# A change to a kernel

A Trainium2 kernel in raw Bass. Each change is traced through the code before it is run; then its result is given, and at the end why.

## The inputs

From the reference program:

~~~python
D_MODEL = 2048
BATCH = 1
SEQ = 256
DEPTH = 1
HEAD_DIM = 128
N_HEADS = D_MODEL // HEAD_DIM
N_FOX_HEADS = N_HEADS // 2
N_NSA_HEADS = N_HEADS - N_FOX_HEADS
NSA_GROUP = 4
NSA_KV_HEADS = N_NSA_HEADS // NSA_GROUP
D_MIX = (N_FOX_HEADS + N_NSA_HEADS) * HEAD_DIM
CMP_BLOCK = 32
CMP_STRIDE = 16
SLC_BLOCK = 64
SLC_TOPK = 16
WINDOW = 512
Q_BLOCK = 128
D_FF = -(-8 * D_MODEL // (3 * 256)) * 256
RMS_EPS = 1e-6
NEG_INF = -1e30
FORCE_SCORE = 1e9
FOX_W = N_FOX_HEADS * HEAD_DIM
NSA_W = N_NSA_HEADS * HEAD_DIM
KV_W = NSA_KV_HEADS * HEAD_DIM
IN_SPLITS = (FOX_W, FOX_W, FOX_W, N_FOX_HEADS, NSA_W, KV_W, KV_W, KV_W, KV_W, KV_W, KV_W, 3 * N_NSA_HEADS)
IN_WIDTH = sum(IN_SPLITS)
N_ATTN_HEADS = 8
ATTN_WIDTH = N_ATTN_HEADS * HEAD_DIM
N_CONV_GROUPS = 8
CONV_CH = N_CONV_GROUPS * HEAD_DIM
MIX_WIDTH = ATTN_WIDTH + CONV_CH
IN_COLS = 3 * ATTN_WIDTH + 2 * CONV_CH
CONV_K = 31
MOBA_BLOCK = 256
MOBA_TOPK = 3
Q_CHUNK = 128
N_MOD = 6
LN_EPS = 1e-5
NEG_INF_2 = -1e30
def setup_inputs(seed=0):
    out = dict(first_inputs(seed))
    for name, value in second_inputs(seed + 1).items():
        if name != "x":
            out[name + "_2"] = value
    return out
def setup_inputs(seed=0):
    import zlib
    import numpy as np
    out = dict(_drawn_inputs(seed))
    spreads = {}
    factors = {'attn_norm': 4.545,
     'fox_q_norm': 8.0,
     'fox_k_norm': 8.0,
     'nsa_q_norm': 8.0,
     'cmp_k_norm': 8.0,
     'slc_k_norm': 8.0,
     'win_k_norm': 8.0,
     'cmp_pos_k': 28.553,
     'cmp_pos_v': 7.786,
     'ffn_norm': 3.858,
     'mix_pre_g_2': 8.0,
     'mix_post_g_2': 181.127,
     'conv_b_2': 57.04,
     'conv_ln_g_2': 171.843,
     'conv_ln_b_2': 179.377,
     'ffn_pre_g_2': 182.105,
     'ffn_post_g_2': 200.0}
    for name, (base, spread) in spreads.items():
        noise = np.random.default_rng([zlib.crc32(name.encode()), seed]).standard_normal(out[name].shape)
        drawn = base * np.exp(spread * noise) if base else spread * noise
        out[name] = __import__('jax').numpy.asarray(drawn.astype(out[name].dtype))
    for name, factor in factors.items():
        out[name] = (out[name] * factor).astype(out[name].dtype)
    return out
~~~

## The kernel

This version passes the check below. Parts that the changes do not touch are left out, as marked.

~~~python
def build_two_blocks(nc, io, out):
    import concourse.bass as bass
    from concourse import mybir
    from contextlib import ExitStack
    import itertools
    F32, F32R = mybir.dt.float32, mybir.dt.float32r
    ACT = mybir.ActivationFunctionType
    ALU = mybir.AluOpType
    AX = mybir.AxisListType
    P = 128
    T, D = io["x"].shape[1], io["x"].shape[2]
    TT = T // P
# ... lines 13 to 18 left out
    CW = 512
# ... lines 20 to 38 left out
    def chunk(w, n0, st, prev=None, k0=0, nu=NU, n_step=0, ada=None, **more):
        c = dict(w=w, n0=n0, n_step=n_step, st=st, prev=prev, k0=k0, nu=nu, C=pos["C"], U=pos["U"],
                 R=pos["R"], ada=None, keep=pending.pop() if pending else None, **more)
        if ada is not None and ada["half"] == 1:
            pending.append(dict(kind=ada["kind"], dst=ada["dst"], row=ada["row"]))
# ... lines 44 to 61 left out
    prev = None
# ... lines 63 to 65 left out
        prev = cons
# ... lines 67 to 80 left out
    def ada_pair(kind, col, dst, step=0, n=1):
# ... lines 82 to 86 left out
        return [dict(kind=kind, col=col, dst=dst, blk=b, row=i, half=h, step=step) for h in range(2)]
    def out_pairs(w, dst, prev, ada, first):
        got = []
        for p in range(2):
            a = ada[p] or [None, None]
            for h in range(2):
# ... lines 93 to 96 left out
                prev = ("add", dst, n, *(("sum", 1) if dst == "x" else ("gated_copy", 3)))
        return got, prev
    HELD = 4
    S_OUT1, prev = out_pairs("w_out", "x", None,
                             [ada_pair("row", 4 * CW * 2, 0), ada_pair("row", 4 * CW * 2 + CW, CW)], "mix1")
    LAST_OUT1 = prev
    def ffn(tag, dst, ada_list, f, prev=None):
# ... lines 104 to 108 left out
        for g, n in enumerate(groups):
            def pair(j, trips, prev):
# ... lines 111 to 113 left out
                elif al:
                    blocks = [al.pop(0) for _ in range(min(trips, len(al)))]
# ... lines 116 to 124 left out
                if trips > 1:
                    for k, m in (("C", 2), ("U", 2 * NU), ("R", 2 * NU)):
                        pos[k] += m * (trips - 1)
                    if a[0]:
                        pos["A"] += 8 * (trips - 1)
                        pending[0]["row"] += trips - 1
                        pending[0]["dst"] += (trips - 1) * (4 if a[0]["kind"] == "col" else CW)
# ... lines 132 to 137 left out
            while j < n:
# ... lines 139 to 142 left out
                if trips > 1:
                    body, _ = pair(j, trips, nxt)
                    steps.append(dict(loop=trips, body=body))
                else:
                    body, _ = pair(j, 1, nxt)
# ... lines 148 to 152 left out
            for p in range(2):
# ... lines 154 to 157 left out
                for h in range(2):
# ... lines 159 to 161 left out
                    how = ("copy" if dst == "y" and g == 0 else "part", None)
                    if g == len(groups) - 1:
                        how = ("sum", 2) if dst == "x" else ("gated_sum", 5)
                    prev = ("add", dst, m, *how)
# ... lines 166 to 169 left out
    S_FFN1, LAST_FFN1 = ffn("", "x", col_blocks, 0, LAST_OUT1)
# ... lines 171 to 173 left out
    MOD_AT = next(c for c in S_FFN1 if "loop" not in c and c["ada"] and c["ada"]["row"] >= N_MOD)
# ... lines 175 to 179 left out
    prev = None
# ... lines 181 to 207 left out
        prev = cons
# ... lines 209 to 221 left out
    LAST_C = {"in1": C_IN1, "out1": S_OUT1[-1]["C"] + 1, "ffn1": S_FFN1[-1]["C"] + 1,
              "in2": S_IN2[-1]["C"] + 1, "out2": S_OUT2[-1]["C"] + 1, "ffn2": S_FFN2[-1]["C"] + 1}
    LAST_U = {"ffn1": S_FFN1[-1]["U"] + S_FFN1[-1]["nu"], "ffn2": S_FFN2[-1]["U"] + S_FFN2[-1]["nu"], "in1": U_IN1, "out2": S_OUT2[-1]["U"] + NU, "in2": S_IN2[-1]["U"] + NU}
    TAIL = S_FFN2[-1]
    assert TAIL["ada"] is None and TAIL["first"] is None
    BY_TILE = {S_FFN1[-1]["C"]: 1, S_OUT2[-1]["C"]: 2, TAIL["C"]: 3}
    HEADS = {S_IN1[0]["C"]: 0, S_IN2[0]["C"]: 2 * NU, S_FFN2[0]["C"]: 3 * NU}
    EARLY_HEAD = 3
    SQUARES = [(0, 0, q) for q in range(D // CW)]
# ... lines 231 to 233 left out
    SQ_AT = {key: n + 1 for n, key in enumerate(SQUARES)}
    TURNS = [c for _, c in IN1 if c[0] != "value"] + [c for _, c in IN2 if c[0] not in ("value", "keep_a")]
    NORMED = [c for _, c in IN1 if c[0] in ("normed", "kv")]
    consumer_of = {}
    def note(steps, last):
        for s in steps:
            for trip in range(s.get("loop", 1)):
                for c in s.get("body", [s]):
                    p = c["prev"]
                    C = c["C"] + 2 * trip
# ... lines 244 to 248 left out
    note(S_FFN1, LAST_FFN1)
# ... lines 250 to 253 left out
    for C in range(len(consumer_of)):
# ... lines 255 to 273 left out
    with top:
# ... lines 275 to 283 left out
        x_res = sb("x_res", [P, TT, D])
# ... lines 285 to 311 left out
        ident = sb("ident", [P, P])
# ... lines 313 to 409 left out
        y_acc = sb("y_acc", [P, TT, D], F32, Ds)
        gate_row2 = sb("gate_row2", [P, D], F32, Ds)
# ... lines 412 to 415 left out
        bank = [top.enter_context(nc.psum_tensor(f"bank{i}", [P, CW], F32)) for i in range(8)]
        def acc(C):
            return [bank[2 * (C % 2)], bank[2 * (C % 2) + 1]]
        TURN = [bank[4], bank[5]]
# ... lines 420 to 432 left out
        ss_act, ms_ready, std_ready, rstd_ready = (sem("ss_act"), sem("ms_ready"), sem("std_ready"),
# ... lines 434 to 436 left out
        y_gated, small_folded = sem("y_gated"), sem("small_folded")
# ... lines 438 to 478 left out
        def wait_read(eng, C, r=None):
            key, value = READ[C]
            eng.wait_ge(READ_SEM[key], at(value, r, 2))
# ... lines 482 to 500 left out
        def keep(eng, prev, t, put, done):
            kind = prev[0]
            src = TURN[t]
# ... lines 504 to 509 left out
            elif kind == "plain" and prev[1] == "kcvc":
                put(heads["kc"][:, :, cols_t], v(0, 2), 1.0)
                put(heads["vc"][:, :, cols_t], v(2, 4), 1.0).then_inc(done, 1)
            elif kind == "plain":
# ... lines 514 to 540 left out
        def _(sp):
            sp.dma_start(rows0[0:KD, :], ROWS0[0][0]).then_inc(gain_loaded, 16)
            for i, (n0, n1) in enumerate(zip(X_CUTS, X_CUTS[1:])):
                for t in range(TT):
                    sp.dma_start(x_res[:, t, n0:n1],
# ... lines 546 to 553 left out
            def load_params(i):
                for dst, src in params[3 * i:3 * i + 3]:
                    sp.dma_start(dst, src).then_inc(params_loaded, 16)
# ... lines 557 to 576 left out
            def load(c, r):
                for u in range(c["nu"]):
# ... lines 579 to 588 left out
                    ada_at = ADA_LATE if c is S_OUT2[0] else ADA_FIRST if c is S_FFN1[0] else ADA_AT
# ... lines 590 to 611 left out
            def load_out1(c, r):
# ... lines 613 to 616 left out
                elif c is S_OUT1[1]:
# ... lines 618 to 633 left out
            run(S_FFN1, sp, load)
# ... lines 635 to 638 left out
            sp.dma_start(gate_row2[:, :], io["ffn_post_g_2"][0].partition_broadcast(P)).then_inc(gate_loaded, 16)
            run(S_FFN2, sp, load)
            for h in range(2):
                sp.wait_ge(x_out, h + 1)
                sp.dma_start(out[0, 0:P, h * D // 2:(h + 1) * D // 2],
                             x_res[:, 0, h * D // 2:(h + 1) * D // 2]).then_inc(out_stored, 16)
            for n, (c0, c1) in enumerate(((0, 1024), (1024, 1536), (1536, D))):
                sp.wait_ge(x_out, 3 + n)
                sp.dma_start(out[0, P:T, c0:c1], x_res[:, 1, c0:c1]).then_inc(out_stored, 16)
            sp.wait_ge(out_stored, 16 * 5)
        @block.gpsimd
        def _(pool):
# ... lines 651 to 744 left out
                pool.wait_ge(ln_add, n + 1)
            for i in range(2, len(ROW_AT)):
                sum_row(i)
        @block.tensor
        def _(pe):
            pe.wait_ge(ident_made, 5)
            pe.wait_ge(gain_loaded, 16)
            pe.transpose(MISC[0][:, 0:KD], rows0[0:KD, :], ident[0:KD, 0:KD]).then_inc(gain_turned, 1)
            def turn_params():
                pe.wait_ge(gain_ready, 1)
                pe.wait_ge(params_loaded, 16 * N_PARAM)
                pe.transpose(MISC[0][:, 0:110], rows0[0:110, :], ident[0:110, 0:110])
                pe.transpose(MISC[0][:, 128:192], rows1[:, :], ident[0:64, 0:64])
                for g in range(CONV_G):
                    ins = pe.transpose(MISC[1][:, 32 * g:32 * g + CONV_K], conv_rows[:, g * P:(g + 1) * P],
                                       ident[0:CONV_K, 0:CONV_K])
                ins.then_inc(cols_turned, 1)
            def turn_x(i):
                j = i % NU
                if i < NU:
                    pe.wait_ge(x_loaded[j if j < 2 else j // 2 + 1], 32)
                else:
                    wait_read(pe, S_OUT1[j // 2]["C"])
                if i >= 2:
                    pe.wait_ge(act_hi_done, i - 1)
                    pe.wait_ge(act_lo_done, i - 1)
                for c in range(KPU):
                    k = KPU * j + c
                    for t in range(TT):
# ... lines 774 to 779 stand in the diff
                def after(u):
                    if u + 2 < NU:
                        turn_x(u + 2)
                gemm(c, None, lambda u: pe.wait_ge(act_hi_done, u + 1), after)
            def in1_gemm(c, r):
                if c is S_IN1[1]:
                    gemm(c, r, after=lambda u: turn_params() if u == 2 else None)
                elif c is S_IN1[3]:
                    gemm(c, r, after=small_gemm)
                elif c is S_IN1[SMALL_OUT + 2]:
                    gemm(c, r, after=lambda u: cum_gemm() if u == 6 else None)
                elif c is S_IN1[-2]:
                    gemm(c, r, after=key_blocks)
                elif c is S_IN1[-1]:
                    gemm(c, r, after=compressed_scores)
                else:
                    gemm(c, r)
            def out1_gemm(c, r):
                if c is S_OUT1[3]:
                    gemm(c, r, after=lambda u: turn_x(NU + u) if u < 6 else None)
                else:
                    gemm(c, r)
            def turn_raw(n, u):
                i = n * NU + u
                if u >= 2:
                    pe.wait_ge(full_ready, i - 2 * NU - 1)
                if u in (2, 3):
                    pe.wait_ge(act_hi_done, i - 1)
                if n == 3:
                    pe.wait_ge(x_new, TT * (KPU * u * P // CW + 1))
                for c in range(KPU):
                    k = KPU * u + c
                    for t in range(TT):
                        ins = pe.transpose(TURN[i % 2][:, (c * TT + t) * P:(c * TT + t + 1) * P],
                                           x_res[:, t, k * P:(k + 1) * P], ident[:, :])
                ins.then_inc(xn_turned, 1)
# ... lines 816 to 822 stand in the diff
                    for c_, t in itertools.product(range(KPU), range(TT)):
                        k = KPU * u + c_
                        ins = pe.matmul(TURN[u][:, (c_ * TT + t) * P:(c_ * TT + t + 1) * P],
                                        x_res[:, t, k * P:(k + 1) * P], ysb[:, 1, t * P:(t + 1) * P], start=True,
                                        stop=True)
                    ins.then_inc(xn_turned, 1)
                def after(u):
                    if u == 0:
                        pe.matmul(MISC[1][:, 0:T], ones[:, :], ysb[:, 1, 0:T], start=True, stop=True).then_inc(
                            rs_spread, 1)
                    if u + 2 < NU:
                        turn_raw(n, u + 2)
                gemm(c, None, lambda u: pe.wait_ge(act_hi_done, n * NU + u + 1), after)
            def small_gemm(u):
                if u == 0:
                    pe.wait_ge(ws_split, 1)
                    pe.wait_ge(cols_ready, 2)
                for kk in range(KPU):
                    k = KPU * u + kk
                    st = ws[:, k, :, :].rearrange("p s n -> p (s n)")
                    pe.matmul(MISC[0][0:2 * N_SMALL, 0:T], st, act_hi[:, k, :], start=(k == 0), stop=False)
                    ins = pe.matmul(MISC[0][0:2 * N_SMALL, 0:T], st, act_lo[:, k, :], start=False,
                                    stop=(k == KD - 1))
                if u == NU - 1:
                    ins.then_inc(small_mm, 1)
            def cum_gemm():
                pe.wait_ge(spread_made, 1)
                pe.wait_ge(small_out, 1)
# ... lines 851 to 857 left out
            def small_fold():
                pe.wait_ge(small_folded, 1)
                for t in range(TT):
                    for part in range(2):
                        ins = pe.matmul(MISC[0][:, t * N_SMALL:(t + 1) * N_SMALL],
                                        ysb[0:2 * N_SMALL, 0, t * P:(t + 1) * P],
                                        ident[0:2 * N_SMALL, part * N_SMALL:(part + 1) * N_SMALL],
                                        start=(part == 0), stop=(part == 1))
                ins.then_inc(small_mm, 1)
            def consume(prev, C, r):
                if prev is None or prev[0] in ("value", "keep_a", "add", "gate"):
                    return
                if prev[0] == "up":
# ... lines 871 to 874 left out
                    for t in range(TT):
                        for c in range(HPC):
                            ins = pe.transpose(TURN[t][:, c * P:(c + 1) * P], zsb[:, t, c * P:(c + 1) * P], ident[:, :])
# ... lines 878 to 888 left out
                for t in range(TT):
                    for c in range(k):
                        ins = pe.transpose(TURN[t][:, c * P:(c + 1) * P], ysb[:, t, c * P:(c + 1) * P], ident[:, :])
                ins.then_inc(turned, 1)
            def products(c, r, u, tiles):
                hi, lo = (act_hi, act_lo) if c["st"] == "act" else (mid_hi, mid_lo)
                A_, nu, U = acc(c["C"]), c["nu"], c["U"] + u
                s = U % SPLIT_SLOTS
                n = HEADS.get(c["C"])
                def part(a, w, stop=False):
                    for kk in range(KPU):
                        k = KPU * u + kk
                        for t in tiles:
                            ins = pe.matmul(A_[t][:, :], a[:, k, t * P:(t + 1) * P], w[:, s, kk, :],
# ... lines 903 to 912 left out
                for kk in range(KPU):
                    k = KPU * u + kk
                    for t in tiles:
                        h_, l_ = hi[:, k, t * P:(t + 1) * P], lo[:, k, t * P:(t + 1) * P]
                        pe.matmul(A_[t][:, :], h_, w_hi[:, s, kk, :], start=(k == 0), stop=False)
                        pe.matmul(A_[t][:, :], l_, w_hi[:, s, kk, :], start=False, stop=False)
                pe.wait_ge(lo_done, at(U + 1, r, 2 * nu))
                return part(hi, w_lo, stop=True)
            def gemm(c, r, before=lambda u: None, after=lambda u: None, units=None):
                C, nu = c["C"], c["nu"]
                by_tile = {TAIL["C"]: SPLIT_SLOTS}.get(C, 1) if C in BY_TILE else 0
                for u in units or range(nu):
# ... lines 925 to 940 left out
                    elif u == nu - by_tile:
# ... lines 942 to 968 left out
            def first_scores(j0):
                C = (C_IN1 if j0 == 0 else LAST_C["in2"])
# ... lines 971 to 976 left out
            def attend(j0, j1, probT, hook=lambda i: None):
                def turn(j):
# ... lines 979 to 981 left out
                    for c in range(3):
                        ins = pe.transpose(bank[j % 2][:, c * P:(c + 1) * P], prob_of(j)[:, c * P:(c + 1) * P],
                                           ident[:, :])
# ... lines 985 to 1010 left out
            def compress(c):
# ... lines 1012 to 1016 left out
                for j in range(c["nu"]):
                    U = c["U"] + j
# ... lines 1019 to 1027 left out
            def key_blocks(u):
# ... lines 1029 to 1033 left out
                if u == 6:
                    pe.wait_ge(kc_n, 1)
                    pe.transpose(MISC[1][:, 3 * HD:3 * HD + 64], kcn[:, :], ident[0:64, 0:64]).then_inc(kc_turned, 1)
# ... lines 1037 to 1057 left out
            def compressed(i):
                if i == 3:
                    pe.wait_ge(cmp_p, 1)
                    pe.wait_ge(vc_ready, 1)
                    for hh in range(2):
                        for t in range(TT):
                            src = cmp_prob[:, t * NSA_H + hh * 4:t * NSA_H + hh * 4 + 4, :].rearrange(
                                "p h n -> p (h n)")
                            ins = pe.transpose(MISC[0][:, (hh * TT + t) * P:(hh * TT + t + 1) * P], src, ident[:, :])
# ... lines 1067 to 1079 left out
            gemm(S_FFN1[0], None, lambda u: pe.wait_ge(act_lo_done, NU + u + 1),
                 lambda u: turn_x(NU + u + 4) if u in (2, 3) else None)
            run(S_FFN1[1:], pe, gemm)
# ... lines 1083 to 1104 left out
        def _(act):
# ... lines 1106 to 1110 left out
            def square(i, t, q, src):
                act.activation(ysb[:, 0, :], src, ACT.Square, accum_out=sq_sum[:, i, t, q:q + 1]).then_inc(ss_act, 1)
                act.wait_ge(ss_act, SQ_AT[i, t, q])
# ... lines 1114 to 1119 left out
            def last_square(prev, C, t):
                _, dst, q, how, i = prev
                if how == "gated_copy":
# ... lines 1123 to 1126 left out
                    square(i, t, q, acc(C - 1)[t][:, :])
                else:
                    if t == 0:
                        act.wait_ge(last_added, 1 if dst == "x" else 2)
                    else:
                        wait_read(act, C - 1)
                    d = x_res if dst == "x" else y_acc
                    square(i, t, q, d[:, t, q * CW:(q + 1) * CW])
            def first_split(c, n):
                def norm_hi(u):
# ... lines 1137 to 1141 left out
                    for cc in range(KPU):
                        k = KPU * u + cc
                        if u < 2:
                            ins = act.activation(act_hi[:, k, :], TURN[i % 2][:, cc * T:(cc + 1) * T], ACT.Identity,
# ... lines 1146 to 1156 left out
            def tile_hi(i):
                act.wait_ge(xn_turned, i + 1)
                for c in range(KPU):
                    k = KPU * (i % NU) + c
                    ins = act.activation(act_hi[:, k, :], TURN[i % 2][:, c * T:(c + 1) * T], ACT.Copy,
# ... lines 1162 to 1166 left out
            def in1_split(c, r):
# ... lines 1168 to 1170 left out
                def after(u):
# ... lines 1172 to 1177 left out
                    if c is S_IN1[0] and u in (5, 7) or c is S_IN1[1] and u in (0, 1):
                        q = {5: 0, 7: 1, 0: 2, 1: 3}[u]
                        act.wait_ge(x_loaded[q + 1], 32)
                        square(0, 0, q, x_res[:, 0, q * CW:(q + 1) * CW])
# ... lines 1182 to 1195 left out
                            blk_hi, 1)
                    if c is S_IN1[-2] and u == 4:
                        act.wait_ge(kc_summed, 1)
                        link(act.activation(kcn[:, :], MISC[1][0:64, 2 * HD:3 * HD], ACT.Square, accum_out=kc_ss[:, 0:1]))
                        act.activation(kc_ss[:, 1:2], kc_ss[:, 0:1], ACT.Sqrt, bias=consts[0:64, 0:1],
                                       scale=1.0 / HD).then_inc(kc_std, 1)
                split(c, r, before, after=after)
            def out1_split(c, r):
                split(c, r, after=lambda u: tile_hi(NU + u - 4) if c is S_OUT1[3] and u >= 4 else None)
            def ffn1_split(c):
                def after(u):
                    if u < 2:
                        tile_hi(NU + u + 4)
                    if u >= 6:
                        tile_hi(NU + u)
                    if u == 5:
                        root(1)
                        act.wait_ge(rstd_ready, 2)
                split(c, None, after=after)
            def pre(prev, C, r):
                if prev is None:
                    return
                A_, free = acc(C - 1), acc_free[(C - 1) % 2]
                kind = prev[0]
                if kind == "gate":
                    q = prev[1]
                    if q >= 1:
                        act.wait_ge(h_ready, at(2 * q, r, 2))
# ... lines 1224 to 1238 stand in the diff
                                             A_[t][:, :], ACT.Copy, scale=rstd[:, 0, t:t + 1] if prev[1] == "fv" else 1.0)
                        if t == TT - 1:
                            ins.then_inc(free, 1)
                elif kind == "keep_a":
                    if prev[1] >= 1:
                        act.wait_ge(glu_ready, 2 * prev[1])
                    for t in range(TT):
                        ins = act.activation(a_keep[:, t, :], A_[t][:, :], ACT.Copy)
                        if t == TT - 1:
                            ins.then_inc(free, 1)
                elif kind == "glu":
                    for t in range(TT):
                        act.activation(zsb[:, t, :], A_[t][:, :], ACT.Sigmoid).then_inc(glu_sig, 1)
                elif kind == "plain":
                    i = TURNS.index(prev)
                    if i >= 1:
                        act.wait_ge(turned, i)
                    for t in range(TT):
                        ins = act.activation(ysb[:, t, :], A_[t][:, :], ACT.Copy,
                                             scale=rstd[:, 0, t:t + 1] if prev[1] == "kcvc" else 1.0)
                        if t == TT - 1:
                            ins.then_inc(free, 1)
                elif kind in ("normed", "kv"):
                    k = HPC if kind == "normed" else NSA_G
                    m = NORMED.index(prev)
                    for t in range(TT):
                        if kind == "kv":
                            act.activation(vals["vs" if prev[1] == "ks" else "vw"][:, t, :, :].rearrange(
                                "p h d -> p (h d)"), A_[t][:, NSA_G * HD:], ACT.Copy, scale=rstd[:, 0, t:t + 1])
                        for h in range(k):
                            link(act.activation(zsb[:, t, h * HD:(h + 1) * HD], A_[t][:, h * HD:(h + 1) * HD],
                                                ACT.Square, scale=rstd[:, 0, t:t + 1],
                                                accum_out=head_ss[:, t * HPC + h:t * HPC + h + 1]))
                    if m >= 1:
# ... lines 1273 to 1278 stand in the diff
                if prev[0] == "up":
                    q = prev[1]
                    k0 = at(prev[2], r, 4)
                    for t in range(TT):
                        act.wait_ge(h_turned, at(2 * q + t + 1, r, 2))
                        act.activation(mid_hi[:, bass.ds(k0, 4), t * P:(t + 1) * P],
                                       TURN[t][:, :].rearrange("p (k t) -> p k t", t=P), ACT.Copy).then_inc(
                            mid_hi_done, 1)
                    return
                i = TURNS.index(prev)
                act.wait_ge(turned, i + 1)
                keep(act, prev, 0, lambda o, s, g: act.activation(o, s, ACT.Copy, scale=g), turn_out_a)
            def product(n):
                k, g = PRODUCTS[n]
                if n == 0 or g // 4 != PRODUCTS[n - 1][1] // 4:
                    act.wait_ge(turn_out_a, TURNS.index(("glu", g // 4)) + 1)
                    act.wait_ge(turn_out_d, TURNS.index(("glu", g // 4)) + 1)
                if n >= N_TMP:
                    act.wait_ge(conv_pool, adds_through(n - N_TMP))
                act.activation(conv_tmp[:, n % N_TMP, :], uT[:, g, k:k + T], ACT.Copy,
                               scale=conv_w_cols[:, g, k:k + 1]).then_inc(conv_prod, 1)
            def split(c, r, before=lambda u: None, units=None, after=lambda u: None):
                prods = list(c.get("products", []))
                for u in units or range(c["nu"]):
                    before(u)
                    R, U = c["R"] + u, c["U"] + u
                    if is_held(c, u):
                        act.wait_ge(held_loaded[u - (NU - HELD)], 16)
                    else:
                        act.wait_ge(raw_loaded[R % RAW_SLOTS], at(16 * (R // RAW_SLOTS + 1), r, 16 * 2 * c["nu"] // 4))
                    if U >= SPLIT_SLOTS:
                        act.wait_ge(parts_used, at(U - SPLIT_SLOTS + 1, r, 2 * c["nu"]))
                    act.activation(w_hi[:, U % SPLIT_SLOTS].rearrange("p k n -> p (k n)"),
                                   raw_of(c, u).rearrange("p k n -> p (k n)"), ACT.Copy).then_inc(hi_done, 1)
                    after(u)
                    for _ in range(-(-len(prods) // (c["nu"] - u))):
# ... lines 1315 to 1320 stand in the diff
                        for t in range(TT):
                            square(4, t, q, y_acc[:, t, q * CW:(q + 1) * CW])
                    if c is S_IN1[SMALL_OUT] and u == 6:
                        act.wait_ge(cols_ready, 2)
                        act.activation(c_act[:, :], cols[:, 64:64 + KD], ACT.Silu).then_inc(c_ready, 1)
                    if c is S_IN1[SMALL_OUT + 1] and u == 6:
                        act.wait_ge(lf_d, 1)
                        link(act.activation(lf[:, 2], lf[:, 1], ACT.Exp, scale=-1.0))
                        act.activation(lf[:, 3], lf[:, 2], ACT.Ln, bias=consts[:, 2:3]).then_inc(lf_a, 1)
                        act.activation(gate_e[:, :, :], small[:, :, FOX_H:], ACT.Exp, scale=-1.0).then_inc(gate_exp, 1)
                if u == c["nu"] - 1:
                    post(c["prev"], c["C"], r)
            def early_split(c, i, j1):
                if j1 - 3 <= i < j1 - 3 + EARLY:
                    split(c, None, units=[i - (j1 - 3)])
            def attend(j0, j1, probT, row_min, row_sum, hook=lambda i: None):
                for i in range(j0, j1 + 3):
                    if i < j1:
                        for t, c0, n in ((0, 0, P), (1, P, T)):
                            act.wait_ge(reduced, 2 * i + t + 1)
                            if i - j0 >= 2:
                                act.wait_ge(p_turned, i - 1)
                            act.activation(prob_of(i)[:, c0:c0 + n], cost_of(i)[:, c0:c0 + n], ACT.Exp,
                                           bias=row_min[:, i % 2, t:t + 1], scale=-1.0,
                                           accum_out=row_sum[:, i % 2, t:t + 1]).then_inc(exped, 1)
                    if j0 + 2 <= i < j1 + 2:
                        j = i - 2
                        act.wait_ge(p_turned, j + 1)
                        if j - j0 >= 2:
# ... lines 1350 to 1375 left out
            ffn1_split(S_FFN1[0])
            run(S_FFN1[1:], act, split)
# ... lines 1378 to 1419 left out
            for t in range(TT):
# ... lines 1421 to 1424 left out
                square(4, t, 3, y_acc[:, t, D - CW:D])
# ... lines 1426 to 1435 left out
        def _(dve):
# ... lines 1437 to 1441 left out
            def dot(t, q):
                cols_q = slice(q * CW, (q + 1) * CW)
                dve.tensor_tensor_reduce(zsb[:, 0, :], y_acc[:, t, cols_q], x_res[:, t, cols_q], 1.0, 0.0, ALU.mult,
                                         ALU.add, x_dot_y[:, t, q:q + 1]).then_inc(dot_done, 1)
                dve.wait_ge(dot_done, TT * q + t + 1)
            def mean_root(i):
                dve.wait_ge(ss_act, SQ_AT[i, 0 if i == 0 else TT - 1, D // CW - 1])
# ... lines 1449 to 1452 left out
            def first_split(c, n):
                def scale(u):
# ... lines 1455 to 1458 left out
                    for cc in range(KPU):
                        k = KPU * u + cc
                        if u < 2:
                            ins = dve.tensor_scalar(zsb[:, i % 2, cc * T:(cc + 1) * T],
                                                    TURN[i % 2][:, cc * T:(cc + 1) * T], norm_scale[:, n, k:k + 1],
                                                    None, ALU.mult)
                            continue
                        ins = dve.scalar_tensor_tensor(zsb[:, i % 2, cc * T:(cc + 1) * T],
                                                       TURN[i % 2][:, cc * T:(cc + 1) * T], norm_scale[:, n, k:k + 1],
# ... lines 1468 to 1479 left out
                for t in range(TT):
                    ins = dve.tensor_scalar(ysb[:, 1, t * P:(t + 1) * P], ident[:, :],
# ... lines 1482 to 1502 left out
            def tile_lo(i):
                dve.wait_ge(xn_turned, i + 1)
                dve.wait_ge(act_hi_done, i + 1)
                for c in range(KPU):
                    k = KPU * (i % NU) + c
                    ins = dve.scalar_tensor_tensor(act_lo[:, k, :], TURN[i % 2][:, c * T:(c + 1) * T],
# ... lines 1509 to 1533 left out
            def whole(kind):
                dst, tmp = ((kcn, vcn), (vcn, kcn))[kind]
                dve.wait_ge(parts_used, CMP[kind]["U"] + 4)
                link(dve.tensor_copy(tmp[:, :], MISC[1 - kind][0:64, HD:2 * HD]))
                return dve.tensor_tensor(dst[:, :], MISC[1 - kind][0:64, 0:HD], tmp[:, :], ALU.add)
            def in1_split(c, r):
# ... lines 1540 to 1542 left out
                def after(u):
                    if c is S_IN1[0] and u == 0:
                        tile_lo(u)
                    if c is S_IN1[0] and u in (5, 7) or c is S_IN1[1] and u in (0, 1):
                        q = {5: 0, 7: 1, 0: 2, 1: 3}[u]
                        x_q = x_res[:, 1, q * CW:(q + 1) * CW]
# ... lines 1549 to 1565 left out
                    if c is S_IN1[2] and u == 2:
                        link(dve.memset(pick[:, :, :], 0.0))
                        for g in range(NSA_G):
                            n0 = CMP_STRIDE * g
                            ins = dve.tensor_tensor(
                                pick[:, g, :].rearrange("p (q n) -> p q n", n=32)[:, :, 0:CMP_STRIDE],
                                ident[0:64, n0:n0 + CMP_STRIDE].unsqueeze(1).to_broadcast([64, 4, CMP_STRIDE]),
                                ident[0:64, 32 + n0:32 + n0 + CMP_STRIDE].unsqueeze(1).to_broadcast([64, 4, CMP_STRIDE]),
# ... lines 1574 to 1623 left out
            def pre(prev, C, r):
                if prev is None:
                    return
                A_, free = acc(C - 1), acc_free[(C - 1) % 2]
                kind = prev[0]
                if kind == "up":
                    q = prev[1]
                    dve.wait_ge(sig_ready, at(2 * q + 2, r, 2))
                    if q >= 1:
                        dve.wait_ge(h_turned, at(2 * q, r, 2))
                    for t in range(TT):
                        if q < FF // CW:
                            ins = dve.scalar_tensor_tensor(zsb[:, t, :], A_[t][:, :], rstd[:, 1, t:t + 1], ysb[:, t, :],
                                                           ALU.mult, ALU.mult)
                        else:
                            ins = dve.tensor_tensor(zsb[:, t, :], A_[t][:, :], ysb[:, t, :], ALU.mult)
                        ins.then_inc(h_ready, 1)
                    return
                if kind == "add":
                    _, dst, n, how, i = prev
                    d = x_res if dst == "x" else y_acc
                    cols_n = slice(n * CW, (n + 1) * CW)
                    for t in range(TT):
                        o = d[:, t, cols_n]
                        if how == "gated_copy":
                            dve.wait_ge(ss_act, SQ_AT[i, t, n])
                            ins = dve.tensor_tensor(o, A_[t][:, :], gate_row1[:, cols_n], ALU.mult)
                        elif how == "copy":
                            ins = dve.tensor_copy(o, A_[t][:, :])
                        else:
                            ins = dve.tensor_tensor(o, A_[t][:, :], o, ALU.add)
                        if t == TT - 1:
                            ins.then_inc(free, 1)
                    if how == "gated_copy":
# ... lines 1658 to 1668 stand in the diff
                    m, i = NORMED.index(prev), TURNS.index(prev)
                    dve.wait_ge(head_std_ready, m + 1)
                    dve.reciprocal(head_rstd[:, :], head_std[:, :]).then_inc(head_sq, 1)
                    dve.wait_ge(head_sq, m + 1)
                    per_head = head_rstd[:, :].rearrange("p (t h) -> p t h", t=TT)
                    link(dve.tensor_tensor(per_head, per_head, rstd[:, 0, :].unsqueeze(2).to_broadcast([P, TT, HPC]),
                                           ALU.mult))
                    if i >= 1:
                        dve.wait_ge(turned, i)
                    for t in range(TT):
                        ins = dve.tensor_tensor(
                            ysb[:, t, 0:k * HD].rearrange("p (h d) -> p h d", d=HD),
                            A_[t][:, 0:k * HD].rearrange("p (h d) -> p h d", d=HD),
                            head_rstd[:, t * HPC:t * HPC + k].unsqueeze(2).to_broadcast([P, k, HD]), ALU.mult)
                        if t == TT - 1:
                            ins.then_inc(free, 1)
                elif kind == "glu":
                    i = TURNS.index(prev)
                    dve.wait_ge(turned, i)
# ... lines 1688 to 1693 stand in the diff
                if prev[0] == "up":
                    q = prev[1]
                    k0 = at(prev[2], r, 4)
                    for t in range(TT):
                        dve.wait_ge(mid_hi_done, at(2 * q + t + 1, r, 2))
                        dve.tensor_tensor(mid_lo[:, bass.ds(k0, 4), t * P:(t + 1) * P],
                                          TURN[t][:, :].rearrange("p (k t) -> p k t", t=P),
                                          mid_hi[:, bass.ds(k0, 4), t * P:(t + 1) * P].bitcast(F32),
                                          ALU.subtract).then_inc(mid_lo_done, 1)
                    return
                dve.wait_ge(turned, TURNS.index(prev) + 1)
                keep(dve, prev, 1, lambda o, s, g: dve.tensor_scalar(o, s, g, None, ALU.mult), turn_out_d)
            conv_n, conv_at = [0], {}
            def conv_step(k, g):
                if k == 0:
                    dve.wait_ge(turn_out_a, TURNS.index(("glu", g // 4)) + 1)
                    dve.wait_ge(turn_out_d, TURNS.index(("glu", g // 4)) + 1)
                else:
                    dve.wait_ge(conv_dve, conv_at[g])
                conv_at[g] = conv_n[0] + 1
                src, wk = uT[:, g, k:k + T], conv_w_cols[:, g, k:k + 1]
                i = CONV_DVE.index(g)
                part = MISC[i // 2][:, (i % 2) * T:(i % 2 + 1) * T] if i < 4 else convT[:, g, :]
                if k == 0:
                    ins = dve.tensor_scalar(part, src, wk, cols[:, 86 + g:87 + g], ALU.mult, ALU.add)
                else:
                    o = part if k < CONV_K - 1 else convT[:, g, :]
                    ins = dve.scalar_tensor_tensor(o, src, wk, part, ALU.mult, ALU.add)
                ins.then_inc(conv_dve, 1)
                conv_n[0] += 1
            def ada_step(c, r, i):
# ... lines 1725 to 1727 left out
                for kk in range(KPU):
# ... lines 1729 to 1731 left out
                    if k == 0:
                        if a["kind"] == "col":
                            dve.wait_ge(ada_summed, 2)
                        elif a["row"] >= 1:
# ... lines 1736 to 1750 left out
            def ada_keep(a, r):
# ... lines 1752 to 1754 left out
                row = gate_row1 if a["kind"] == "row" else gate_row2
                o = row[:, bass.ds(at(a["dst"], r, CW), CW)]
# ... lines 1757 to 1768 left out
            def split(c, r, before=lambda u: None, after=lambda u: None, units=None):
                nu = c["nu"]
                conv = list(c.get("conv", []))
                for u in units or range(nu):
                    before(u)
                    R, U = c["R"] + u, c["U"] + u
# ... lines 1775 to 1782 left out
                    for _ in range(-(-len(conv) // (nu - u))):
# ... lines 1784 to 1787 left out
                    if c is S_FFN1[0]:
# ... lines 1789 to 1796 left out
                        ada_keep(c["keep"], r)
                    if c is S_IN1[SMALL_OUT + 1] and u == 3:
                        dve.wait_ge(small_mm, 2)
                        dve.tensor_tensor(small[:, :, :], MISC[0][:, 0:TT * N_SMALL].rearrange("p (t n) -> p t n", t=TT),
                                          rstd[:, 0, :].unsqueeze(2).to_broadcast([P, TT, N_SMALL]),
                                          ALU.mult).then_inc(small_out, 1)
                    if u == 3:
                        pre(c["prev"], c["C"], r)
                    if c is S_IN1[SMALL_OUT] and u == 3:
                        dve.wait_ge(small_mm, 1)
                        dve.tensor_copy(ysb[0:2 * N_SMALL, 0, 0:T], MISC[0][0:2 * N_SMALL, 0:T]).then_inc(
                            small_folded, 1)
                    if c is S_IN1[SMALL_OUT + 1] and u == 3:
                        dve.wait_ge(small_out, 1)
                        link(dve.tensor_tensor(lf[:, 0], small[:, :, 0:FOX_H],
                                               forget_bias[:, :].unsqueeze(1).to_broadcast([P, TT, FOX_H]), ALU.add))
                        dve.scalar_tensor_tensor(lf[:, 1], lf[:, 0], -1.0, lf[:, 0], ALU.mult, ALU.max).then_inc(lf_d, 1)
                        link(dve.tensor_scalar(lf[:, 4], lf[:, 0], 0.0, None, ALU.min))
                    if c is S_IN1[SMALL_OUT + 3] and u == 1:
                        dve.wait_ge(cum_summed, 1)
                        dve.tensor_copy(cumT[:, :, :].rearrange("p g t -> p (g t)"), MISC[0][:, :]).then_inc(
                            cum_copied, 1)
                    if c is S_IN1[SMALL_OUT + 2] and u == 1:
                        dve.wait_ge(lf_a, 1)
                        dve.tensor_tensor(lf[:, 5], lf[:, 3], lf[:, 4], ALU.subtract).then_inc(lf_d, 1)
                        dve.wait_ge(lf_d, 2)
                        dve.wait_ge(spread_zero, 1)
                        dve.tensor_copy(spread[:, :, :, :, 0], lf[:, 5].rearrange("p t (g a) -> p t g a", a=4)).then_inc(
                            spread_made, 1)
# ... lines 1826 to 1831 stand in the diff
                    ada_step(c, r, 3)
                post(c["prev"], c["C"], r)
            def early_split(c, i, j1):
                if j1 - 2 <= i < j1 - 2 + EARLY:
                    split(c, None, units=[i - (j1 - 2)])
            def attend(j0, j1, row_min, row_sum, row_inv, hook=lambda i: None):
                for i in range(j0, j1 + 4):
                    if i < j1:
                        b = JOBS[i]
                        tab = {"mask2": lambda: mask2[:, :], "alibi": lambda: alibi[:, b["h"], :],
                               "mask": lambda: None}[b["table"]]()
                        if b["decay"]:
                            dve.wait_ge(decay_made, b["h"] + 1)
                        dve.wait_ge(scored, i + 1)
                        if i - j0 >= 2:
                            dve.wait_ge(exped, 2 * (i - 1))
                        for t, c0, n in ((0, 0, P), (1, P, T)):
                            dve.tensor_tensor_reduce(cost_of(i)[:, c0:c0 + n], bank[2 + i % 2][:, c0:c0 + n],
                                                     (tab[:, T - n:T] if not b["decay"] else
                                                      near[:, b["h"], :] if t == 0 else tabs[:, b["h"], :]),
                                                     1.0, 3.0e38, ALU.add, ALU.min,
                                                     row_min[:, i % 2, t:t + 1]).then_inc(reduced, 1)
                    if j0 < i <= j1:
                        j = i - 1
                        b = JOBS[j]
                        dve.wait_ge(exped, 2 * j + 2)
                        link(dve.reciprocal(row_inv[:, j % 2, :], row_sum[:, j % 2, :]))
                        if b["gate"] is not None:
                            link(dve.tensor_tensor(row_inv[:, j % 2, :], row_inv[:, j % 2, :],
# ... lines 1861 to 1870 left out
            def last_add(prev, C, t):
                _, dst, q, how, i = prev
                A_, free = acc(C - 1), acc_free[(C - 1) % 2]
                if t == 0:
                    dve.wait_ge(half_done, BY_TILE[C - 1])
                else:
                    dve.wait_ge(parts_used, LAST_U["out2" if how == "gated_copy" else "ffn1" if dst == "x" else "ffn2"])
                if how == "gated_copy":
                    dve.wait_ge(ss_act, SQ_AT[i, t, q])
                d = x_res if dst == "x" else y_acc
                o = d[:, t, q * CW:(q + 1) * CW]
                if how == "gated_copy":
                    ins = dve.tensor_tensor(o, A_[t][:, :], gate_row1[:, q * CW:(q + 1) * CW], ALU.mult)
                else:
                    ins = dve.tensor_tensor(o, A_[t][:, :], o, ALU.add)
# ... lines 1886 to 1888 left out
                elif how == "gated_copy":
                    ins.then_inc(y_copied, 1)
                    dve.wait_ge(y_copied, 1)
                else:
                    ins.then_inc(last_added, 1)
                    dve.wait_ge(last_added, 1 if dst == "x" else 2)
            def gated_add(q):
                for t in range(TT):
                    cols_q = slice(q * CW, (q + 1) * CW)
                    dve.scalar_tensor_tensor(x_res[:, t, cols_q], y_acc[:, t, cols_q], rstd[:, 3, t:t + 1],
                                             x_res[:, t, cols_q], ALU.mult, ALU.add).then_inc(x_new, 1)
            def gated_out(t, c0, c1):
                dve.scalar_tensor_tensor(x_res[:, t, c0:c1], y_acc[:, t, c0:c1], rstd[:, 5, t:t + 1],
                                         x_res[:, t, c0:c1], ALU.mult, ALU.add).then_inc(x_out, 1)
            along, across = zsb[:, 0, 0:32], zsb[:, 0, 32:64]
            dve.memset(ident[:, :], 0.0).then_inc(ident_made, 1)
# ... lines 1905 to 1909 left out
            for q in range(4):
                quad = slice(32 * q, 32 * q + 32)
                dve.tensor_tensor(ident[quad, quad], along[quad, :], across[quad, :], ALU.is_equal).then_inc(ident_made, 1)
# ... lines 1913 to 1936 left out
            ffn1_split(S_FFN1[0])
            run(S_FFN1[1:], dve, split)
# ... lines 1939 to 1979 left out
            dve.wait_ge(ss_act, SQ_AT[3, 1, 3])
# ... lines 1981 to 1992 left out
            dve.wait_ge(ss_act, SQ_AT[4, 1, 3])
# ... lines 1994 to 2005 left out
            for t in range(TT):
                last_add(LAST_FFN2, LAST_C["ffn2"], t)
                dve.wait_ge(ss_act, SQ_AT[5, t, 3])
                dve.tensor_tensor(y_acc[:, t, q3], y_acc[:, t, q3], gate_row2[:, q3], ALU.mult).then_inc(y_gated, 1)
# ... lines 2010 to 2013 left out
                dve.wait_ge(y_gated, TT * (D // CW) - 1 + t)
# ... lines 2015 to 2042 left out
~~~

## The check

Each version is built for the chip and then run in the instruction-level simulator with its race detector on. The run must end, and the outputs must be finite and agree with the reference within bounds. A version can fail by a data race, a semaphore race, a deadlock, NaN or inf, wrong values, a read of memory that it has not written, or a refusal by the build. The simulator fills memory that was never written with NaN and refuses most reads of bytes that still belong to an earlier tile.

## Change 1, to the kernel above

~~~diff
--- before.py
+++ after.py
@@ -774,6 +774,9 @@
                         ins = pe.transpose(TURN[i % 2][:, (c * TT + t) * P:(c * TT + t + 1) * P],
                                            x_res[:, t, k * P:(k + 1) * P], ident[:, :])
                 ins.then_inc(xn_turned, 1)
+            def keep_busy(n):
+                for _ in range(n):
+                    pe.matmul(TURN[1][:, 0:P], ident[:, :], ident[:, :], start=True, stop=True)
             def early_gemm(c):
                 turn_x(0)
                 turn_x(1)
@@ -816,7 +819,9 @@
             def first_gemm(c, n):
                 if n == 2:
                     wait_read(pe, S_FFN1[-1]["C"])
+                    keep_busy(13)
                 else:
+                    keep_busy(20)
                     pe.wait_ge(x_new, TT)
                 pe.wait_ge(diag_made, n - 1)
                 for u in range(2):
@@ -1224,15 +1229,9 @@
                     for t in range(TT):
                         g = rstd[:, 1, t:t + 1] if q < FF // CW else 1.0
                         act.activation(ysb[:, t, :], A_[t][:, :], ACT.Silu, scale=g).then_inc(sig_ready, 1)
-                elif kind == "add" and prev[4] is not None:
-                    _, dst, n, how, i = prev
+                elif kind == "add" and prev[3] == "gated_copy":
                     for t in range(TT):
-                        if how == "gated_copy":
-                            square(i, t, n, A_[t][:, :])
-                        else:
-                            wait_read(act, C - 1)
-                            d = x_res if dst == "x" else y_acc
-                            square(i, t, n, d[:, t, n * CW:(n + 1) * CW])
+                        square(prev[4], t, prev[2], A_[t][:, :])
                 elif kind == "value":
                     for t in range(TT):
                         ins = act.activation(vals[prev[1]][:, t, prev[2]:prev[2] + HPC, :].rearrange("p h d -> p (h d)"),
@@ -1273,6 +1272,14 @@
                         act.wait_ge(head_sq, m)
                     act.activation(head_std[:, :], head_ss[:, :], ACT.Sqrt, bias=consts[:, 0:1],
                                    scale=1.0 / HD).then_inc(head_std_ready, 1)
+            def finished_squares(prev, C):
+                if prev is None or prev[0] != "add" or prev[4] is None or prev[3] == "gated_copy":
+                    return
+                _, dst, n, _, i = prev
+                wait_read(act, C - 1)
+                for t in range(TT):
+                    d = x_res if dst == "x" else y_acc
+                    square(i, t, n, d[:, t, n * CW:(n + 1) * CW])
             def post(prev, C, r):
                 if prev is None or prev[0] in ("value", "keep_a", "add", "gate"):
                     return
@@ -1315,6 +1322,8 @@
                         product(prods.pop(0))
                     if u == 3:
                         pre(c["prev"], c["C"], r)
+                    if u == 5:
+                        finished_squares(c["prev"], c["C"])
                     if u == 5 and c in S_OUT2[1:]:
                         wait_read(act, c["C"] - 1)
                         q = c["prev"][2]
@@ -1658,11 +1667,6 @@
                         wait_read(dve, C - 1)
                         for t in range(TT):
                             dot(t, n)
-                    if how == "gated_sum":
-                        for t in range(TT):
-                            dve.wait_ge(ss_act, SQ_AT[i, t, n])
-                            o = d[:, t, cols_n]
-                            dve.tensor_tensor(o, o, gate_row2[:, cols_n], ALU.mult).then_inc(y_gated, 1)
                     return
                 if kind in ("normed", "kv"):
                     k = HPC if kind == "normed" else NSA_G
@@ -1688,6 +1692,12 @@
                     for t in range(TT):
                         dve.wait_ge(glu_sig, 2 * prev[1] + t + 1)
                         dve.tensor_tensor(ysb[:, t, :], zsb[:, t, :], a_keep[:, t, :], ALU.mult).then_inc(glu_ready, 1)
+            def gate_sum(prev):
+                _, dst, n, how, i = prev
+                for t in range(TT):
+                    dve.wait_ge(ss_act, SQ_AT[i, t, n])
+                    o = y_acc[:, t, n * CW:(n + 1) * CW]
+                    dve.tensor_tensor(o, o, gate_row2[:, n * CW:(n + 1) * CW], ALU.mult).then_inc(y_gated, 1)
             def post(prev, C, r):
                 if prev is None or prev[0] in ("value", "keep_a", "add", "gate"):
                     return
@@ -1826,6 +1836,8 @@
                         dve.wait_ge(gate_exp, 1)
                         link(dve.tensor_scalar(gate_e[:, :, :], gate_e[:, :, :], 1.0, None, ALU.add))
                         dve.reciprocal(gates[:, :, :], gate_e[:, :, :]).then_inc(gates_ready, 1)
+                    if u == 5 and c["prev"] and c["prev"][0] == "add" and c["prev"][3] == "gated_sum":
+                        gate_sum(c["prev"])
                 if u < nu - 1:
                     return
                 if c["ada"] and nu < 7:
~~~

### Trace

1. Diff in order.
 - PE gains `keep_busy(n)`: n fp32 matmuls of `ident` by `ident` into `TURN[1][:, 0:P]` (bank 5), with no semaphore.
 - `first_gemm` calls it with 13 after `wait_read` for n == 2, and with 20 before `wait_ge(x_new, TT)` otherwise.
 - ACT `pre` keeps only the `gated_copy` squares. The other squares (`sum`, `gated_sum`) leave unit 3.
 - ACT gains `finished_squares`, which waits with `wait_read(act, C - 1)` and squares `x_res` or `y_acc` into `ysb[:, 0, :]`, raising `ss_act`.
 - ACT `split` calls it at u == 5, after `after(u)` and the products.
 - DVE `pre` loses the `gated_sum` multiply. `gate_sum` holds it, raising `y_gated`.
 - DVE `split` calls `gate_sum` at u == 5.

2. `keep_busy` operands. `ident` is an F32 [128,128] SBUF tile, complete since the `ident_made` 5 wait at the head of the PE stream. The output is 128 fp32 columns of one bank, 512 bytes per partition, with start=True. TensorE may write it, and `small_fold` already uses `ident` as a moving operand. The operands are legal.

3. Can `keep_busy(13)` hit a reader of bank 5? In ffn1, the readers of TURN[1] are ACT's `mid_hi` copy and DVE's `mid_lo` subtract. `mid_lo` waits on `mid_hi_done`, and `mid_lo` comes before the last add in the DVE stream. The PE has just passed `wait_read(pe, S_FFN1[-1]["C"])`, which stands for that last add, so both engines are past bank 5. The next real writer, `TURN[u]` for u = 1, is on the PE too; the Trainium skill's tensor engine page says matmuls start and complete in program order. The junk is overwritten with start=True before `xn_turned` rises.

4. Can `keep_busy(20)` for n = 3 hit one? It runs straight after the last out2 gemm. Readers of `TURN` in in2 turn projections that feed the attention and conv operands of out2. The lines between in2 and out2 are left out, so no unseen reader can be named or excluded. Nothing printed shows one live.

5. Which chunks have their squares moved? `out_pairs` ends with `prev = ("add", dst, n, *(("sum", 1) if dst == "x" else ("gated_copy", 3)))`. For out1, each chunk's output is added in the next chunk: S_OUT1[1], [2], [3] handle n = 0, 1, 2 with i = 1. `LAST_OUT1 = prev` is the fourth add, n = 3, i = 1, and it is handed on by `ffn("", "x", col_blocks, 0, LAST_OUT1)`. Is it treated by a special tail? `BY_TILE` lists only `S_FFN1[-1]`, `S_OUT2[-1]` and `TAIL`, not S_OUT1[-1]. So the add with q = 3 is the `prev` of `S_FFN1[0]`, handled inside its `split`.

6. S_OUT1[1] by hand. At u = 3 ACT `pre` does nothing now; DVE adds into `x_res`. At u = 5 ACT waits for the acc release and squares t = 0, 1. Each square raises `ss_act` and waits for its `SQ_AT` value. The sequence of (1, t, q) pairs is unchanged. `x_res` columns are complete, and `ysb[:, 0, :]` has no other user in out1 in the printed lines. S_OUT1[3] also has `tile_hi(NU + u - 4)` at u >= 4: u = 5 runs `tile_hi(NU + 1)` before the squares, and that waits for `xn_turned`, which comes from `turn_x(NU + u)` on the PE. `turn_x` waits on the release of `S_OUT1[j // 2]`, a DVE add, not on a square. That one proceeds.

7. S_FFN1[0] by hand on ACT. `ffn1_split` passes an `after` with `if u == 5: root(1)` and then `act.wait_ge(rstd_ready, 2)`. In `split`, the order within one unit is: the `w_hi` copy, `after(u)`, products, `if u == 3: pre(...)`, `if u == 5: finished_squares(...)`. Before the change:
 - u = 3: `pre` makes squares (1, 0, 3) and (1, 1, 3).
 - u = 5: `root(1)`, then the wait on `rstd_ready`.

 After the change:
 - u = 3: `pre` falls through for `("add", "x", 3, "sum", 1)`.
 - u = 5: `after(5)` runs `root(1)` and waits for `rstd_ready` >= 2 first; only then would `finished_squares` be reached.

8. Does `rstd_ready` 2 need those squares? `mean_root(i)` on DVE begins with `dve.wait_ge(ss_act, SQ_AT[i, 0 if i == 0 else TT - 1, D // CW - 1])`. For i = 1 that is `SQ_AT[1, 1, 3]`, the last square of the set. `square` gives `ss_act` one increment per key, and `act.wait_ge(ss_act, SQ_AT[i, t, q])` after each pins the count. With squares through (1, 1, 2) done, `ss_act` stands two short of `SQ_AT[1, 1, 3]`. The body of `root` is left out, but its semaphores `ms_ready`, `std_ready`, `rstd_ready` form the chain mean, root, reciprocal, and `rstd[:, 1, ...]` is what the gate projection scales by. The second `rstd_ready` therefore comes after `mean_root(1)` passes.

9. Could another route raise `ss_act`? Every printed increment is inside ACT's own `square`, later in ACT's stream. `last_square` serves the by-tile chunks, which come later still. So ACT waits on DVE's second rstd, DVE waits on `ss_act`, and the missing increments stand behind ACT's wait in its own stream. The cycle holds on every schedule.

10. Remaining places. Squares of ffn1's last group (i = 2) and ffn2's (i = 5) move to u = 5 with no `root` between. `gate_sum` waits for `SQ_AT[i, t, n]`, which ACT supplies at its u = 5 from `wait_read(act, C - 1)`, raised by DVE's add at u = 3, so no loop there. It multiplies in place only after the square has read `y_acc`. In S_OUT2 `finished_squares` returns at once for `gated_copy`, so its order against the (4, t, q) squares is unchanged.

11. Weighing. Bank 5 junk writes are the only other open risk, and only for n = 3; they come much later. The certain fault is met first: in S_FFN1[0], ACT's `act.wait_ge(rstd_ready, 2)` precedes the two squares that `mean_root(1)` needs. The forecast is a hang there, with ACT and DVE stuck and the PE starved behind them.

Verdict before the run: it deadlocks (chance of passing: 4 in 100).

### Result

The version deadlocked.

~~~text
DeadlockException: Deadlock detected!
simulate(): machine quiescent with 8 timeline(s) still parked — deadlock:
  Core 0: DVE waits for ACT, ACT waits for DVE.
  The program has branches, so an instruction said to be still to come may never run.
  Core 0: DVE is stuck at I-17903 (TensorReduce, kernel.py:1458): ss_act (Sem128) is 10 and must be >= 12. ACT I-14256 (Activation, kernel.py:1117) would add 1, but comes 2 instructions after I-14253, where ACT is stuck; 33 more instructions would add to it.
  Core 0: ACT is stuck at I-14253 (Activation, kernel.py:1123): ms_ready (Sem129) is 1 and must be >= 2. DVE I-17903 (TensorReduce, kernel.py:1458) would add 1, but DVE is stuck at it; 3 more instructions would add to it.
  Core 0: SP is stuck at I-396 (DMACopy, kernel.py:585): lo_done (Sem109) is 134 and must be >= 135. DVE I-17914 (TensorTensor, kernel.py:1788) would add 1, but comes 6 instructions after I-17903, where DVE is stuck; 505 more instructions would add to it.
  Core 0: PL is stuck at I-2499 (EventSemaphore, just before kernel.py:724): turn_out_a (Sem147) is 9 and must be >= 10. ACT I-15237 (Activation, kernel.py:1297) would add 1, but comes 543 instructions after I-14253, where ACT is stuck; 5 more instructions would add to it.
  Core 0: PE is stuck at I-5385 (EventSemaphore, just before kernel.py:922): act_lo_done (Sem139) is 14 and must be >= 15. DVE I-17918 (TensorScalarPtr, kernel.py:1517) would add 1, but comes 9 instructions after I-17903, where DVE is stuck; 17 more ins
~~~

## Trying a fix

Steps 7 to 9 found this fault. DVE at `mean_root(1)` reads `ss_act` 10 and needs 12; ACT inside `root(1)` reads `ms_ready` 1 and needs 2, two instructions before its next square. The squares must precede `after(u)` at unit 5.

~~~diff
--- before.py
+++ after.py
@@ -1318,4 +1318,6 @@
                     act.activation(w_hi[:, U % SPLIT_SLOTS].rearrange("p k n -> p (k n)"),
                                    raw_of(c, u).rearrange("p k n -> p (k n)"), ACT.Copy).then_inc(hi_done, 1)
+                    if u == 5:
+                        finished_squares(c["prev"], c["C"])
                     after(u)
                     for _ in range(-(-len(prods) // (c["nu"] - u))):
@@ -1323,6 +1325,4 @@
                     if u == 3:
                         pre(c["prev"], c["C"], r)
-                    if u == 5:
-                        finished_squares(c["prev"], c["C"])
                     if u == 5 and c in S_OUT2[1:]:
                         wait_read(act, c["C"] - 1)
~~~

ACT had already passed its unit 5 `w_hi` copy when it stuck, so both squares can now raise `ss_act` from 10 to 12 before `root(1)`. Their add stands at DVE's unit 3. The message's 1 + 33 remaining increments make 44 in all, matching 4 + 5 * 8, so no square is lost. In `S_OUT1[3]` the squares now precede a `tile_hi`, without a cycle. The junk writes to bank 5 before n == 3 remain the main risk. Chance of passing: 84 in 100.

The patched version passed the check.

The run confirms that the two squares now come ahead of `root(1)`, that no second fault was hidden, and that the bank 5 writes raise no fault in the check; the patched version was not run on a chip. The patch cures the fault and keeps every part of the change. In `S_OUT1[3]` it gives up `tile_hi(NU + 1)` running ahead of the squares. The total "4 + 5 * 8" rests partly on the left-out lines of `SQUARES`.

## Why change 1 failed

The deciding rule comes from the code: an engine cannot supply an increment that stands behind its own wait. The Trainium skill's PSUM page gives ACT and DVE strict FIFO queues. Before the change, `pre` made both squares at u == 3, two units ahead of `root(1)`. A chip would hang too, since the cycle lies in program order and semaphore counts; not run there.

The trace in hindsight. The forecast was right, and steps 7 and 8 decided it: `after(5)` precedes `finished_squares`, and `ss_act` stands two short. Step 9 is false in "ACT waits on DVE's second rstd": ACT is stuck earlier, on `ms_ready`, at a line that lies among those left out between `square` and `last_square`. The body of `root` was left out, and step 8 inferred the chain from semaphore names; the message confirms its first link, and the cycle needs no more than that link. Step 3 took the meaning of `READ` without its lines, and its list of bank 5 readers in ffn1 is short: `ffn1_split` also calls `tile_hi`, which reads `TURN[i % 2]`, though in `S_FFN1[0]`, ahead of the last add. Step 4 left the bank 5 writes for n = 3 open; the patched version keeps both `keep_busy` calls and passed, so the check found no fault there. Step 10's "no `root` between" rested partly on left-out lines; the pass agrees with it.

To carry over. When work that raises a semaphore is moved later in an engine's stream, check everything between the old and the new place, hooks of single chunks included, for a wait whose producer needs those increments, directly or through other engines. A chunk that inherits `prev` from the phase before is easy to miss.
